# A change to a kernel

A Trainium2 kernel in raw Bass. Each change is traced through the code before it is run; then its result is given, and at the end why.

## The inputs

From the reference program:

~~~python
D_MODEL = 1024
BATCH = 1
SEQ = 256
DEPTH = 2
CHUNK = 64
N_A_LAYERS = DEPTH // 2
N_B_LAYERS = DEPTH - N_A_LAYERS
N_DENSE_LAYERS = (DEPTH + 1) // 2
N_MOE_LAYERS = DEPTH // 2
A_HEADS = 8
A_HEAD_DIM = D_MODEL // A_HEADS
A_WIDTH = A_HEADS * A_HEAD_DIM
A_CONV = 4
A_IN_COLS = 4 * A_WIDTH + 2 * A_HEADS
B_Q_HEADS = 16
B_KV_HEADS = 4
B_HEAD_DIM = 64
B_GROUP = B_Q_HEADS // B_KV_HEADS
WINDOW = 128
WINDOW_CHUNKS = WINDOW // CHUNK
BAND = (WINDOW_CHUNKS + 1) * CHUNK
REL_BUCKETS = 32
REL_MAX_DIST = 128
D_FF = 2816
N_EXPERTS = 8
TOP_K = 2
D_FF_EXPERT = 3584
MOE_BLOCK = 256
EPS = 1e-6
kernel_name = "hybrid_yoco_deltanet_swa_sink_moe"
_drawn_inputs = setup_inputs
def setup_inputs(seed: int = 0) -> dict:
    key = jax.random.key(seed)
    ks = iter(jax.random.split(key, 32))
    f32 = jnp.float32
    def nrm(shape, scale):
        return jax.random.normal(next(ks), shape, f32) * scale
    def gain(shape):
        return 1.0 + nrm(shape, 0.02)
    dt = jnp.exp(jax.random.uniform(next(ks), (N_A_LAYERS, A_HEADS), f32,
                                    math.log(1e-3), math.log(1e-1)))
    return {
        "x": nrm((BATCH, SEQ, D_MODEL), 1.0),
        "attn_norm_w": gain((DEPTH, D_MODEL)),
        "ffn_norm_w": gain((DEPTH, D_MODEL)),
        "a_w_in": nrm((N_A_LAYERS, D_MODEL, A_IN_COLS), D_MODEL ** -0.5),
        "a_conv_w": nrm((N_A_LAYERS, A_CONV, 3 * A_WIDTH), A_CONV ** -0.5),
        "a_a_log": jnp.log(jax.random.uniform(next(ks), (N_A_LAYERS, A_HEADS), f32, 1.0, 16.0)),
        "a_dt_bias": dt + jnp.log(-jnp.expm1(-dt)),
        "a_onorm_w": gain((N_A_LAYERS, A_HEAD_DIM)),
        "a_w_out": nrm((N_A_LAYERS, A_WIDTH, D_MODEL), A_WIDTH ** -0.5),
        "kv_norm_w": gain((D_MODEL,)),
        "w_kv": nrm((D_MODEL, 2 * B_KV_HEADS * B_HEAD_DIM), D_MODEL ** -0.5),
        "b_w_q": nrm((N_B_LAYERS, D_MODEL, B_Q_HEADS * B_HEAD_DIM), D_MODEL ** -0.5),
        "b_sinks": nrm((N_B_LAYERS, B_Q_HEADS), 0.5),
        "b_w_o": nrm((N_B_LAYERS, B_Q_HEADS * B_HEAD_DIM, D_MODEL), (B_Q_HEADS * B_HEAD_DIM) ** -0.5),
        "rel_bias": nrm((REL_BUCKETS, B_Q_HEADS), 0.5),
        "ffn_w_gate": nrm((N_DENSE_LAYERS, D_MODEL, D_FF), D_MODEL ** -0.5),
        "ffn_w_up": nrm((N_DENSE_LAYERS, D_MODEL, D_FF), D_MODEL ** -0.5),
        "ffn_w_down": nrm((N_DENSE_LAYERS, D_FF, D_MODEL), D_FF ** -0.5),
        "moe_router": nrm((N_MOE_LAYERS, D_MODEL, N_EXPERTS), D_MODEL ** -0.5),
        "moe_w_gate": nrm((N_MOE_LAYERS, N_EXPERTS, D_MODEL, D_FF_EXPERT), D_MODEL ** -0.5),
        "moe_w_up": nrm((N_MOE_LAYERS, N_EXPERTS, D_MODEL, D_FF_EXPERT), D_MODEL ** -0.5),
        "moe_w_down": nrm((N_MOE_LAYERS, N_EXPERTS, D_FF_EXPERT, D_MODEL), D_FF_EXPERT ** -0.5),
        "final_norm_w": gain((D_MODEL,)),
    }
def setup_inputs(seed=0):
    import zlib
    import numpy as np
    out = dict(_drawn_inputs(seed))
    spreads = {}
    factors = {'kv_norm_w': 4.477, 'b_sinks': 40.213, 'final_norm_w': 7.971}
    for name, (base, spread) in spreads.items():
        noise = np.random.default_rng([zlib.crc32(name.encode()), seed]).standard_normal(out[name].shape)
        drawn = base * np.exp(spread * noise) if base else spread * noise
        out[name] = __import__('jax').numpy.asarray(drawn.astype(out[name].dtype))
    for name, factor in factors.items():
        out[name] = (out[name] * factor).astype(out[name].dtype)
    return out
~~~

## The kernel

This version passes the check below. Parts that the changes do not touch are left out, as marked.

~~~python
import math
from contextlib import ExitStack
import numpy as np
import concourse.bass as bass
from concourse import mybir
F32 = mybir.dt.float32
F32R = mybir.dt.float32r
I32 = mybir.dt.int32
U32 = mybir.dt.uint32
ALU = mybir.AluOpType
ACT = mybir.ActivationFunctionType
AX = mybir.AxisListType
P = 128
T, D = 256, 1024
NT, KT = T // P, D // P
# ... lines 16 to 18 left out
JP = H // 2
# ... lines 20 to 26 left out
FF, FS = 2816, 256
E, TOPK = 8, 2
FE, ES = 3584, 512
NF, NE = FF // FS, FE // ES
# ... lines 31 to 85 left out
        self.eng, self.sem, self.base, self.n = eng, sem, 0, 0
# ... lines 87 to 96 left out
def trunk(nc, ins, consts, cat, out):
    ctx = ExitStack()
    with ctx:
        def sb(name, shape, dt=F32):
            return ctx.enter_context(nc.sbuf_tensor(name, shape, dt))
        def sem(name):
            return ctx.enter_context(nc.semaphore(name))
# ... lines 104 to 107 left out
        h = sb("h", [P, NT, D])
# ... lines 109 to 112 left out
        xn_space = sb("xn_space", [P, NT * D + 16])
        xn = nc.alloc_sbuf_tensor_at("xn", [P, NT, D], F32, offset=xn0)
        rows = [sb(f"norm_row{k}", [P, D]) for k in range(2)]
# ... lines 116 to 122 left out
        ws0 = -(-nc.sbuf_base // 64) * 64
        ws = nc.alloc_sbuf_tensor_at("ws", [P, 28672], F32, offset=ws0)
        def rounded(name, words, at):
            return nc.alloc_sbuf_tensor_at(name, [P, words], F32R, offset=at)
        whi = [rounded(f"weights_hi{k}", 4096, ws0 + 4 * o_) for k, o_ in enumerate((20480, 16384, 8192))]
        wlo = [rounded(f"weights_lo{k}", 4096, ws0 + 4 * o_) for k, o_ in enumerate((24576, 12288, 4096))]
        first_chunk = nc.alloc_sbuf_tensor_at("first_chunk", [P, KT * ES], F32, offset=ws0 + 4 * 24576)
        qhi = [rounded(f"qkv_hi{k}", 4096, ws0 + 4 * o_) for k, o_ in enumerate((11776, 16896))]
        qlo = [rounded(f"qkv_lo{k}", 4096, slot0 + 4 * k * KT * 512) for k in range(3)]
        x0h = rounded("qkv_x_hi", KT * T, ws0 + 4 * 24064)
        x0l = rounded("qkv_x_lo", KT * T, xn0)
        last_hi = rounded("last_down_hi", 2048, ws0 + 4 * 18432)
        last_lo = rounded("last_down_lo", 2048, ws0 + 4 * 10240)
        last_hTh = rounded("last_hidden_hi", 512, ws0 + 4 * 14336)
        last_hTl = rounded("last_hidden_lo", 512, ws0 + 4 * 22528)
        hTh = rounded("hidden_hi", 512, ws0 + 4 * 1024)
        hTl = rounded("hidden_lo", 512, ws0 + 4 * 1536)
        end_hTh = rounded("end_hidden_hi", 512, xn0 + 4 * D)
# ... lines 141 to 146 stand in the diff
        xn_rows = nc.dram_tensor("xn_rows", (T + P, D), F32, kind="Internal").ap()
        h_rows = nc.dram_tensor("h_rows", (T + P, D), F32, kind="Internal").ap()
        bias_rows = nc.dram_tensor("bias_rows", (QH, RELS + 1), F32, kind="Internal")
        def K(name):
            o, n = cat[name]
# ... lines 152 to 162 left out
        def rstd_of(k):
            return k if k < 3 else k - 1
# ... lines 165 to 168 left out
        g8 = [view(s, 0, KT, 512) for s in slot]
        d4 = [view(s, 0, 4, D) for s in slot]
# ... lines 171 to 197 left out
        gT = xn[:, :, :].rearrange("p t (h c) -> p (t h) c", c=T)
# ... lines 199 to 211 left out
        PT = view(ws, 2304, T)
        ye = view(ws, 2560, D)
        sel = view(ws, 3584, NT, E)
        slot_rhs = view(ws, 3600, NT, 2)
        xg_e = xn[:, 0, :]
        ss = view(sm, 352, 5, NT, 2)
        rs = view(sm, 12, 6, NT)
# ... lines 219 to 256 left out
        wi = view(sm, 640, NT, ITEMS + 2)
        posc = view(sm, 690, NT)
        wcur = view(sm, 692, NT)
        half = view(sm, 694, 2)
        den2 = view(sm, 696, NT, 1)
# ... lines 262 to 268 stand in the diff
        s_xta, s_xtv = sem("s_xta"), sem("s_xtv")
        s_xth, s_xtl = sem("s_xth"), sem("s_xtl")
        q_hi, q_lo, q_lop, s_x0h, s_x0l = (sem(n) for n in ("q_hi", "q_lo", "q_lop", "s_x0h", "s_x0l"))
        s_h = sem("s_h")
        w_hi = [sem(f"w_hi{k}") for k in range(3)]
# ... lines 274 to 303 left out
        m_P, m_gath, m_X, m_Pt, m_PT = (sem(n) for n in ("m_P", "m_gath", "m_X", "m_Pt", "m_PT"))
        m_Xl = sem("m_Xl")
        s_rows, m_slot, m_next, m_now = (sem(n) for n in ("s_rows", "m_slot", "m_next", "m_now"))
        s_hback = sem("s_hback")
        m_rows, m_added, m_turn, m_free = (sem(n) for n in ("m_rows", "m_added", "m_turn", "m_free"))
        m_g, m_u, m_t, m_d = (sem(n) for n in ("m_g", "m_u", "m_t", "m_d"))
# ... lines 310 to 316 stand in the diff
        w_in, conv_w = ins["a_w_in"], ins["a_conv_w"]
        NATIVE = {0: 0, 2: 1, 4: 2}
        first_gate = view(slot[1], KT * FS, KT, FS)
        class Mlp:
            def __init__(self, g, u, t, d, act, hid, hT, hTl, first, cols):
                self.g, self.u, self.t, self.d, self.act, self.hid, self.hT, self.hTl = g, u, t, d, act, hid, hT, hTl
                self.first, self.cols = first, cols
        ffn = Mlp(f_g, f_u, f_t, f_d, f_act, f_hid, f_hT, f_hTl, 0, KT * FS)
# ... lines 325 to 330 stand in the diff
        block = ctx.enter_context(nc.Block())
        def cols(w, c0, n):
            return w[:, c0:c0 + n].rearrange("(k p) n -> p k n", p=P)
        @block.sync
        def _(sp):
            sp.dma_start(h[:, :, :], ins["x"][0].rearrange("(t p) d -> p t d", p=P)).then_inc(s_x, 16)
            def load(k, dst, src, free=None, count=0):
                if free is not None:
                    sp.wait_ge(free, count)
                sp.dma_start(dst, src).then_inc(loaded[k], 16)
            sp.wait_ge(s_const, 16)
# ... lines 342 to 348 stand in the diff
                elif c < 9:
                    load(c % 3, g8[c % 3], cols(w, c0, 512), s_proj, 4 * (c - 3) + 4)
                else:
                    load(c % 3, g8[c % 3], cols(w, c0, 512), s_gate_mm, 2)
            wg, wu, wd = ins["ffn_w_gate"][0], ins["ffn_w_up"][0], ins["ffn_w_down"][0]
            gf = [view(s, 0, KT, FS) for s in slot]
            df = view(slot[2], 0, 2, D)
            def ffn_gu(k, w, s, free, count):
                load(k, gf[k], w[:, bass.ds(s * FS, FS)].rearrange("(k p) n -> p k n", p=P), free, count)
# ... lines 358 to 364 stand in the diff
            with sp.Fori(2, NF) as s:
                ffn_gu(0, wg, s, w_lo[0], 2 * s)
                ffn_gu(1, wu, s, w_lo[1], 2 * s)
                ffn_d(s - 1, w_lo[2], 2 * s - 2)
            ffn_d(NF - 1, w_lo[2], 2 * NF - 2)
            load(0, g8[0], cols(ins["w_kv"], 0, 512), w_lo[0], 2 * NF)
            load(1, g8[1], cols(ins["b_w_q"][0], 0, 512), w_lo[1], 2 * NF)
            load(2, g8[2], cols(ins["b_w_q"][0], 512, 512), w_lo[2], 2 * NF)
            mg, mu, md = ins["moe_w_gate"][0], ins["moe_w_up"][0], ins["moe_w_down"][0]
            sp.wait_ge(f_g, NF)
            sp.dma_start(view(first_chunk, 0, KT, ES), cols(mg[0], 0, ES)).then_inc(s_first, 16)
            load(0, g8[0], cols(ins["b_w_o"][0], 0, 512), s_vmm2, 2)
            load(1, g8[1], cols(ins["b_w_o"][0], 512, 512), s_qmm, 2)
            load(2, d4[2], md[0][0:ES, :].rearrange("(k p) n -> p k n", p=P), s_qmm, 4)
            load(0, g8[0], cols(mg[0], ES, ES), s_aw, 3)
            load(1, g8[1], cols(mu[0], 0, ES), s_aw, 4)
            for t in range(NT):
                sp.wait_ge(s_h, 8 + 2 * t + 2)
                sp.dma_start(h_rows[t * P:(t + 1) * P, :], h[:, t, :]).then_inc(s_rows, 16)
            sp.dma_start(h_rows[T:T + P, :], h[:, 0, :]).then_inc(s_rows, 16)
            for t in range(NT):
                sp.wait_ge(s_xn, 4 * 3 + 2 * t + 2)
                sp.dma_start(xn_rows[t * P:(t + 1) * P, :], xn[:, t, :]).then_inc(s_rows, 16)
            sp.dma_start(xn_rows[T:T + P, :], xn[:, 0, :]).then_inc(s_rows, 16)
            load(1, g8[1], cols(mu[0], ES, ES), w_lo[1], 2 * NF + 2)
            sp.wait_ge(s_items, 1)
            n_more = sp.value_load(n_item[0:1, 0:1], min_val=E - 1, max_val=ITEMS - 1)
            def e_load(i, e, e1, last):
                def gu(k, w, x, f, s):
                    load(k, g8[k], w[bass.ds(x, 1), :, bass.ds(f * ES, ES)].rearrange("e (k p) n -> p (e k) n", p=P),
# ... lines 395 to 399 left out
                with sp.Fori(2, NE) as f:
                    gu(0, mg, e, f, i * NE + f)
                    gu(1, mu, e, f, i * NE + f)
                    dn(f - 1, i * NE + (f - 1))
                if not last:
                    gu(0, mg, e1, 0, i * NE + NE)
                    gu(1, mu, e1, 0, i * NE + NE)
                if last:
                    load(0, d4[0],
                         md[bass.ds(e, 1), (NE - 1) * ES:FE, :].rearrange("e (k p) n -> p (e k) n", p=P),
                         w_lo[0], i * (2 * NE) + (2 * NE + 2 * NF))
                else:
                    dn(NE - 1, i * NE + (NE - 1))
                if not last:
                    gu(0, mg, e1, 1, i * NE + (NE + 1))
                    gu(1, mu, e1, 1, i * NE + (NE + 1))
                    load(2, d4[2],
                         md[bass.ds(e1, 1), 0:ES, :].rearrange("e (k p) n -> p (e k) n", p=P),
                         w_lo[2], i * (2 * NE) + (2 * NE + 2 * NF))
            with sp.Fori(0, n_more) as i:
                e = sp.value_load(e_item[0:1, bass.ds(i, 1)], min_val=0, max_val=E - 1)
                e1 = sp.value_load(e_item[0:1, bass.ds(i + 1, 1)], min_val=0, max_val=E - 1)
                e_load(i, e, e1, False)
            e = sp.value_load(e_item[0:1, bass.ds(n_more, 1)], min_val=0, max_val=E - 1)
# ... lines 424 to 430 stand in the diff
        @block.gpsimd
        def _(pool):
            link = Chain(pool, pch)
            pool.dma_start(alog, ins["a_a_log"][0:1, :].to_broadcast([P, H])).then_inc(s_small, 16)
            pool.dma_start(dtb, ins["a_dt_bias"][0:1, :].to_broadcast([P, H])).then_inc(s_small, 16)
# ... lines 436 to 445 left out
            def norm_rstd(k):
                r = rstd_of(k)
                for t in range(NT):
                    pool.wait_ge(s_ss, 4 * r + (t + 3 if k == 5 else 2 * t + 2))
                    a = rs[:, r, t:t + 1]
                    link(pool.tensor_scalar(a, ss[:, r, t, 0:1], ss[:, r, t, 1:2], EPS, ALU.add, ALU.add))
                    pool.tensor_tensor(a, a, half2[:, 0:1], ALU.pow).then_inc(s_rstd, 1)
            pool.wait_ge(s_const, 16)
            norm_rstd(0)
            for c in range(6):
                pool.wait_ge(q_hi, 2 * c + 2 if c else 1)
                w_ = slice(2048, 4096) if c else slice(0, 2048)
                pool.tensor_tensor(qlo[c % 3][:, w_], slot[c % 3][:, w_], qhi[(c + 1) % 2][:, w_].bitcast(F32),
                                   ALU.subtract).then_inc(q_lop, 1)
# ... lines 460 to 481 left out
            pool.sem_inc(m_free, 1)
# ... lines 483 to 485 left out
            with pool.Fori(0, n_more) as i:
# ... lines 487 to 491 left out
                pool.wait_ge(m_y, i * 2 + 2)
                pool.wait_ge(m_now, i + 1)
                pool.sem_inc(m_turn, 1)
                pool.indirect_dma_start(out=h_rows[:, :],
                                        out_offset=bass.IndirectOffsetOnAxis(ap=slot_row[1][:, 0:1], axis=0),
                                        in_=ye, in_offset=None, compute_op=ALU.add).then_inc(m_added, 16)
                pool.wait_ge(m_added, i * 16 + 16)
                pool.sem_inc(m_free, 1)
# ... lines 500 to 502 left out
        def _(act):
# ... lines 504 to 506 left out
            def row_load(k):
                if k >= 4:
                    act.wait_ge(s_xn, 4 * (k - 4) + 4)
                act.dma_start(rows[k % 2][:, :], names[k].to_broadcast([P, D])).then_inc(s_row[k % 2], 16)
            def square(k, t, q, h_done=None, count=0):
                if h_done is not None:
                    act.wait_ge(h_done, count)
                act.activation(sq_junk[:, 2 * t + q, :], h[:, t, q * 512:(q + 1) * 512], ACT.Square, scale=D ** -0.5,
                               accum_out=ss[:, rstd_of(k), t, q:q + 1]).then_inc(s_ss, 1)
# ... lines 516 to 519 left out
            def turned(k, groups=range(4)):
                if k not in NATIVE:
                    for g in groups:
                        t, q = divmod(g, 2)
                        act.wait_ge(s_tp, 4 * rstd_of(k) + g + 1)
                        act.activation(view(xth, 0, KT, T)[:, 4 * q:4 * q + 4, t * P:(t + 1) * P],
                                       bank[6 + q][:, :].rearrange("p (a b) -> p a b", b=P),
                                       ACT.Copy).then_inc(s_xth, 1)
                    return
                for g in (g for g in groups if g % 2 == 0):
                    act.wait_ge(s_tp, 4 * rstd_of(k) + g + 1)
                    act.activation(xt[:, 0:4, (g // 2) * P:(g // 2 + 1) * P],
                                   bank[6][:, :].rearrange("p (a b) -> p a b", b=P), ACT.Copy).then_inc(s_xta, 1)
            def q_round(c, j):
# ... lines 534 to 537 left out
                w_ = slice(2048 * j, 2048 * j + 2048)
                act.activation(qhi[(c + 1) % 2][:, w_], slot[c % 3][:, w_], ACT.Copy).then_inc(q_hi, 1)
            sq_junk = view(ws, 0, 4, 512)
            n0 = cat["minus_half"][0] + cat["minus_half"][1]
            act.dma_start(cst[:, 0:n0], consts[:, 0:n0]).then_inc(s_const, 16)
            row_load(0)
            act.dma_start(convrow[0:96, :], conv_w[0].rearrange("j (t c) -> (j t) c", c=P)).then_inc(s_cwin, 16)
            act.dma_start(wtail, w_in[0][:, 4 * D:4 * D + 16].rearrange("(k p) n -> p k n", p=P)).then_inc(s_tlin, 16)
            for t in range(NT):
# ... lines 547 to 553 stand in the diff
                act.wait_ge(s_xta, t + 1)
                act.wait_ge(s_xtv, t + 1)
                act.activation(view(x0h, 0, KT, T)[:, :, t * P:(t + 1) * P], xt[:, :, t * P:(t + 1) * P],
                               ACT.Copy).then_inc(s_x0h, 1)
            def conv_silu(n):
# ... lines 559 to 562 left out
            def first_tap(n):
# ... lines 564 to 573 left out
                act.activation(conv[:, n % 2, :], bank[n % 4][:, 0:T], ACT.Copy,
                               scale=cw[:, 72 + ct:73 + ct]).then_inc(s_tap, 1)
# ... lines 576 to 582 left out
            act.activation(beta, tail[:, :, 0:JP], ACT.Exp, scale=-1.0).then_inc(s_bexp, 1)
# ... lines 584 to 614 left out
            for lv in range(1, LEVELS):
                for g in range(2):
                    n = 2 * lv + g
                    act.wait_ge(s_X, n + 1)
                    act.activation(xs[:, g * 8:(g + 1) * 8, :], bank[g][:, :].rearrange("p (a b) -> p a b", b=C),
                                   ACT.Copy).then_inc(s_xs, 1)
            for g in range(2):
                act.wait_ge(s_wmm, g + 1)
                for par in range(2):
                    act.activation(wT[:, 8 * g:8 * g + 8, par, :], bank[2 + par][:, :].rearrange("p (a b) -> p a b", b=C),
                                   ACT.Copy).then_inc(s_w, 1)
# ... lines 626 to 629 left out
            for n in range(1, NC):
# ... lines 631 to 634 left out
                for j in range(JP):
                    a = act.activation(o2[:, j, :], bank[2][:, j * DH:(j + 1) * DH], ACT.Copy,
                                       scale=egq[:, n * JP + j:n * JP + j + 1])
# ... lines 638 to 641 left out
            def w_round(m, k, s, freed=None, count=0, to=None):
                n = m.cols // 2
# ... lines 644 to 646 left out
                if freed is not None:
                    act.wait_ge(freed, count)
                for j in range(2):
                    act.activation(hi[:, j * n:(j + 1) * n], slot[k][:, j * n:(j + 1) * n],
                                   ACT.Copy).then_inc(w_hi[k], 1)
# ... lines 652 to 658 stand in the diff
            squares(1, s_h, 0, [1])
            turned(1, (2, 3))
            row_load(4)
            row_load(5)
            def silu(m, s, first=False):
# ... lines 664 to 667 left out
            def hid_round(m, s, to=hTh):
                act.wait_ge(m.t, s + 1)
                act.activation(to[:, :], bank[2][:, :], ACT.Copy).then_inc(m.hT, 1)
            def f_hid_round(s, last=False):
                act.wait_ge(f_hid, s + 1)
                if not last:
                    act.wait_ge(f_d, s)
                act.activation((last_hTh if last else hTh)[:, :], hid, ACT.Copy).then_inc(f_hT, 1)
            def rounds(m, s, extra=None, more=True, down=True, between=None, last=False):
# ... lines 677 to 681 left out
                if more or last:
# ... lines 683 to 705 left out
            def fold(i):
                act.wait_ge(loaded[i], 16 * (PRE_A[i] + 1))
                for kt in range(KT):
                    a = act.activation(g8[i][:, kt, :], g8[i][:, kt, :], ACT.Copy, scale=wcol[min(i, 1)][:, kt:kt + 1])
# ... lines 710 to 719 left out
            act.activation(kN.rearrange("p a b -> p (a b)"), bank[0][:, :], ACT.Copy).then_inc(s_kT, 1)
            kT4 = kT2.rearrange("p (j par) t -> p j par t", par=2)
            own, other = (view(bank[b], 0, 2, T) for b in (0, 1))
            for par in range(2):
                act.activation(kT4[par * C:par * C + C, :, par, :], own[par * C:par * C + C, :, :], ACT.Copy)
            act.wait_ge(s_kmm, 2)
            for par in range(2):
                a = act.activation(kT4[C - par * C:P - par * C, :, par, :], other[C - par * C:P - par * C, :, :],
                                   ACT.Copy)
            a.then_inc(s_kT, 1)
            def queries(g):
                act.wait_ge(s_qmm, g + 1)
                act.activation(qT2[:, 2 * g:2 * g + 2, :], bank[3 + g % 2][:, :].rearrange("p (a b) -> p a b", b=T),
                               ACT.Copy, scale=HD ** -0.5).then_inc(s_qT, 1)
# ... lines 734 to 747 left out
            for g in range(PAIRS // 2):
                for n in range(NC):
# ... lines 750 to 755 left out
                    if nk == 1 or w == P:
                        act.activation(dst[0:w, 0:2 * nk, :], src[0:w, 0:2 * nk, :], ACT.Copy).then_inc(s_pTc, 2)
                    else:
                        act.activation(dst[:, 0:2, :], src[:, 0:2, :], ACT.Copy).then_inc(s_pTc, 1)
                        act.activation(dst[0:w, 2:4, :], src[0:w, 2:4, :], ACT.Copy).then_inc(s_pTc, 1)
# ... lines 761 to 764 left out
            act.wait_ge(s_first, 16)
            for j in range(2):
                w_ = slice(2048 * j, 2048 * j + 2048)
                act.activation(whi[0][:, w_], first_chunk[:, w_], ACT.Copy).then_inc(w_hi[0], 1)
# ... lines 769 to 772 left out
            act.activation(gt[:, :, 1], gt[:, :, 1], ACT.Exp).then_inc(s_ge, 1)
            w_round(moe, 1, 0)
            def gathered(n):
                for q in range(2):
                    act.wait_ge(m_gath, n * 2 + (q + 1))
# ... lines 778 to 790 stand in the diff
                s0 = i * NE
                rounds(moe, s0 + 1)
                rounds(moe, s0 + 2, extra=turned_back if last else None)
                with act.Fori(3, NE - 1) as f:
                    rounds(moe, s0 + f)
                rounds(moe, s0 + (NE - 1), between=None if last else lambda: gathered(i + 1), more=not last,
                       down=not last, last=last)
                if not last:
                    rounds(moe, s0 + NE, extra=lambda: out_half(i))
# ... lines 800 to 806 left out
            with act.Fori(0, n_more) as i:
                e_pass(i, False)
            e_pass(n_more, True)
            hid_round(moe, n_more * NE + (NE - 1), end_hTh)
            out_half(n_more, True)
# ... lines 812 to 817 stand in the diff
            def norm_x(k, t):
                r = rstd_of(k)
                if t == 0 and k != 2:
                    dve.wait_ge(s_row[k % 2], 16 * (k // 4 + 1))
                dve.wait_ge(s_rstd, 2 * r + t + 1)
                if k == 2:
                    for q in range(2):
                        c = slice(q * 512, (q + 1) * 512)
                        dve.tensor_scalar(xn[:, t, c], h[:, t, c], rs[:, r, t:t + 1], None, ALU.mult).then_inc(s_xn, 1)
                    return
                for q in range(2):
                    c = slice(q * 512, (q + 1) * 512)
                    dve.scalar_tensor_tensor(out=xn[:, t, c], in0=h[:, t, c], scalar=rs[:, r, t:t + 1],
                                             in1=rows[k % 2][:, c], op0=ALU.mult, op1=ALU.mult).then_inc(s_xn, 1)
            def norm_xn(k):
                for t in range(NT):
                    norm_x(k, t)
            def turned(k, tiles=range(NT)):
                for g in (2 * t + 1 for t in tiles):
                    dve.wait_ge(s_tp, 4 * rstd_of(k) + g + 1)
                    dve.tensor_copy(xt[:, 4:8, (g // 2) * P:(g // 2 + 1) * P],
                                    bank[7][:, :].rearrange("p (a b) -> p a b", b=P)).then_inc(s_xtv, 1)
            norm_xn(0)
            turned(0)
            def q_rest(c, j):
                dve.wait_ge(q_hi, 2 * c + j + 1)
                w_ = slice(2048 * j, 2048 * j + 2048)
                dve.tensor_tensor(qlo[c % 3][:, w_], slot[c % 3][:, w_], qhi[(c + 1) % 2][:, w_].bitcast(F32),
                                  ALU.subtract).then_inc(q_lo, 1)
            for t in range(NT):
                dve.wait_ge(s_x0h, t + 1)
                v = lambda x: view(x, 0, KT, T)[:, :, t * P:(t + 1) * P]
                dve.tensor_tensor(v(x0l), xt[:, :, t * P:(t + 1) * P], v(x0h).bitcast(F32),
                                  ALU.subtract).then_inc(s_x0l, 1)
# ... lines 852 to 875 left out
            for hp in range(2):
                r = slice(hp * C, hp * C + C)
# ... lines 878 to 888 left out
            for hp in range(2):
                r = slice(hp * C, hp * C + C)
# ... lines 891 to 909 left out
            for g in range(4):
# ... lines 911 to 921 left out
                us = slice(4 * g, 4 * g + 4)
# ... lines 923 to 930 left out
            for b in range(4):
                dve.wait_ge(s_gram, b + 1)
                us = slice(4 * b, 4 * b + 4)
# ... lines 934 to 941 left out
            for g in range(2):
                us = slice(8 * g, 8 * g + 8)
                link(dve.tensor_tensor(tT[:, us, :], eye, um[0][:, us, :], ALU.subtract))
            for g in range(4):
                dve.wait_ge(s_kvt, g + 5)
                us = slice(4 * g, 4 * g + 4)
                dve.tensor_tensor(vb[:, us, :], bank[[5, 7][g % 2]][:, :].rearrange("p (a b) -> p a b", b=DH),
                                  wide(bf[:, us], DH), ALU.mult).then_inc(s_kvs, 1)
            for lv in range(LEVELS):
                for g in range(2):
                    us = slice(8 * g, 8 * g + 8)
                    if lv == 0:
                        dve.wait_ge(s_X, g + 1)
                        dve.tensor_tensor(tm[:, us, :], eye, bank[g][:, :].rearrange("p (a b) -> p a b", b=C),
                                          ALU.subtract).then_inc(s_T, 1)
                    else:
                        dve.wait_ge(s_DD, 2 * (lv - 1) + g + 1)
                        if lv < LEVELS - 1:
                            t_ = half_cols(tm[:, us, :], lv, 0)
                            link(dve.tensor_tensor(t_, t_, half_cols(bank[2 + g][:, :].rearrange("p (a b) -> p a b", b=C),
                                                                     lv, 0), ALU.subtract))
                        t_ = half_cols(tT[:, us, :], lv, 1)
                        dve.tensor_tensor(t_, t_, half_cols(bank[[4, 6][g]][:, :].rearrange("p (a b) -> p a b", b=C),
                                                            lv, 1), ALU.subtract).then_inc(s_T, 1)
# ... lines 966 to 981 left out
            def scale_out(n):
                us = slice(n * JP, n * JP + JP)
# ... lines 984 to 986 left out
            def gate_out(n):
                tok = slice(n * C, n * C + C)
# ... lines 989 to 992 left out
            for n in range(1, NC):
                for hf in range(2):
                    js = slice(2 * hf, 2 * hf + 2)
                    dve.wait_ge(s_vmm, 2 * (n - 1) + hf + 1)
                    dve.tensor_tensor(vnew[:, js, :], u[:, n * JP + 2 * hf:n * JP + 2 * hf + 2, :],
                                      bank[hf][:, 0:2 * DH].rearrange("p (a b) -> p a b", b=DH),
                                      ALU.subtract).then_inc(s_v, 1)
                if n < NC - 1:
                    for hf in range(2):
                        dve.wait_ge(s_smm, 2 * n + hf + 1)
                        for j in range(2 * hf, 2 * hf + 2):
                            for hp in range(2):
                                c0 = 32 + 16 * hp + n * JP + j
# ... lines 1006 to 1025 left out
            def add_half(t, q, sem_in, base, banks):
                dve.wait_ge(sem_in, base + 2 * t + q + 1)
                hs = h[:, t, q * 512:q * 512 + 512]
                dve.tensor_tensor(hs, hs, bank[banks[2 * t + q]][:, :], ALU.add).then_inc(s_h, 1)
# ... lines 1030 to 1033 left out
            def w_rest(m, k, s, hi=None, to=None):
                n = m.cols // 2
                hi, to = (whi[k], wlo[k]) if to is None else (hi, to)
                for j in range(2):
                    dve.wait_ge(w_hi[k], s * 2 + (2 * m.first + j + 1))
                    c = slice(j * n, j * n + n)
                    dve.tensor_tensor(to[:, c], slot[k][:, c], hi[:, c].bitcast(F32),
                                      ALU.subtract).then_inc(w_lo[k], 1)
# ... lines 1042 to 1044 left out
            def x_rest(t):
                for q in range(2):
                    dve.wait_ge(s_xth, 2 * t + q + 1)
                    v = lambda x: view(x, 0, KT, T)[:, 4 * q:4 * q + 4, t * P:(t + 1) * P]
                    dve.tensor_tensor(v(xtl), bank[6 + q][:, :].rearrange("p (a b) -> p a b", b=P),
                                      v(xth).bitcast(F32), ALU.subtract).then_inc(s_xtl, 1)
# ... lines 1051 to 1054 left out
            for j in range(2):
                dve.wait_ge(w_hi[0], j + 1)
                dve.tensor_tensor(view(wlo[0], 1024 * j, 4, FS), first_gate[:, 4 * j:4 * j + 4, :],
                                  view(whi[0], 1024 * j, 4, FS).bitcast(F32), ALU.subtract).then_inc(w_lo[0], 1)
# ... lines 1059 to 1069 left out
            def hid_rest(m, s, hi=hTh, to=hTl):
                dve.wait_ge(m.hT, s + 1)
                dve.tensor_tensor(to[:, :], bank[2][:, :], hi[:, :].bitcast(F32), ALU.subtract).then_inc(m.hTl, 1)
            def f_hid_rest(s, hi=hTh, to=hTl):
                dve.wait_ge(f_hT, s + 1)
                dve.wait_ge(f_hid, s + 1)
                dve.tensor_tensor(to[:, :], hid, hi[:, :].bitcast(F32), ALU.subtract).then_inc(f_hTl, 1)
            def rests(m, s, extra=None, more=True, down=True, between=None, last=False):
# ... lines 1078 to 1084 left out
                if last:
# ... lines 1086 to 1126 left out
            def masked_scores(g):
# ... lines 1128 to 1130 left out
                for n in range(NC):
# ... lines 1132 to 1134 left out
                    for j in range(2):
                        r, c0 = 2 * n + j, score_at[n][1] + j * L
                        i_ = dve.tensor_tensor_reduce(out=sc[b][:, r, k0:k1], in0=bank[score_at[n][0]][:, c0:c0 + L],
                                                      in1=bias[:, 2 * g + j, b0:b0 + L], scale=1.0,
# ... lines 1139 to 1167 left out
            link(dve.memset(wcur, 0.0))
            for j in range(2):
                dve.wait_ge(w_hi[0], 2 * NF + j + 1)
                w_ = slice(2048 * j, 2048 * j + 2048)
                dve.tensor_tensor(wlo[0][:, w_], first_chunk[:, w_], whi[0][:, w_].bitcast(F32),
                                  ALU.subtract).then_inc(w_lo[0], 1)
            def top_two(t):
                dve.wait_ge(s_log, t + 1)
                dve.wait_ge(s_rstd, 2 * rstd_of(4) + t + 1)
                link(dve.tensor_scalar(logit[:, t, :], bank[4][:, t * 8:t * 8 + 8], rs[:, rstd_of(4), t:t + 1], None,
# ... lines 1178 to 1194 left out
            dve.tensor_tensor(gt[:, :, 1], top8[:, :, 1], top8[:, :, 0], ALU.subtract).then_inc(s_gd, 1)
# ... lines 1196 to 1201 left out
            dve.tensor_tensor(slot_rhs[:, :, 0], K("token"), pos[:, :, 0], ALU.subtract).then_inc(m_P, 1)
# ... lines 1203 to 1211 left out
            def one_hot(n):
# ... lines 1213 to 1216 left out
                dve.tensor_tensor(slot_rhs[:, :, 0], K("token"), posc, ALU.subtract).then_inc(m_P, 1)
# ... lines 1218 to 1222 left out
            def advance(i):
                dve.wait_ge(m_free, i + 1)
# ... lines 1225 to 1228 left out
            def gathered(n):
                for q in range(2):
                    dve.wait_ge(m_X, n * 2 + (q + 1))
                    c = slice(q * 512, (q + 1) * 512)
                    dve.tensor_tensor(xel[:, c], bank[5 + q][:, :], xeh[:, c].bitcast(F32),
                                      ALU.subtract).then_inc(m_Xl, 1)
            def scattered(n, half_):
                if half_ == 0:
                    dve.wait_ge(s_hback, 16)
                    link(dve.tensor_copy(wcur, wi[:, :, bass.ds(n, 1)].rearrange("p a b -> p (a b)")))
                for t in range(NT):
# ... lines 1240 to 1253 stand in the diff
                def second():
                    advance(i)
                    slots(i + 1)
                rests(moe, s0 + 1, extra=None if last else lambda: one_hot(i + 1))
                rests(moe, s0 + 2, extra=None if last else second)
                with dve.Fori(3, NE - 1) as f:
                    rests(moe, s0 + f)
                rests(moe, s0 + (NE - 1), between=None if last else lambda: gathered(i + 1), more=not last,
                      down=not last, last=last)
                if not last:
                    rests(moe, s0 + NE, extra=lambda: out_half(i))
# ... lines 1265 to 1295 left out
                e_pass(i, False)
            link.end(n_more)
            e_pass(n_more, True)
            hid_rest(moe, n_more * NE + (NE - 1), end_hTh, end_hTl)
            out_half(n_more, True)
# ... lines 1301 to 1307 stand in the diff
            def turn(k, tiles=range(NT)):
                for t in tiles:
                    for q in range(2):
                        if k == 4:
                            pe.wait_ge(s_h, 8 + 2 * t + q + 1)
                        else:
                            pe.wait_ge(s_xn, 4 * k + 2 * t + q + 1)
# ... lines 1315 to 1318 left out
                        for j in range(4):
                            kt = 4 * q + j
                            m = pe.transpose(bank[6 + q][:, j * P:(j + 1) * P],
                                             (h if k == 4 else xn)[:, t, kt * P:(kt + 1) * P], ident)
# ... lines 1323 to 1347 left out
            def product(dst, ah, al, bh, bl, start, stop):
                pe.matmul(dst, ah, bh, start=start, stop=False, skip_group_check=True)
                pe.matmul(dst, ah, bl, start=False, stop=False, skip_group_check=True)
                return pe.matmul(dst, al, bh, start=False, stop=stop, skip_group_check=True)
            def qkv_tile(c, j, half):
                wh, wl = view(qhi[(c + 1) % 2], 0, KT, 512), view(qlo[c % 3], 0, KT, 512)
                xh_, xl_ = view(x0h, 0, KT, T), view(x0l, 0, KT, T)
                col = slice(j * P, (j + 1) * P)
# ... lines 1356 to 1374 left out
            def gate(c, t):
# ... lines 1376 to 1379 left out
                for hh in range(2):
                    for kt in range(KT):
                        m = pe.matmul(b[:, hh * T:hh * T + T], g8[c % 3][:, kt, (2 * t + hh) * P:(2 * t + hh + 1) * P],
# ... lines 1383 to 1426 left out
            for b in range(4):
                for j in range(JP):
                    for hp in range(2):
                        c = slice(hp * C, hp * C + C)
# ... lines 1431 to 1454 left out
            for lv in range(LEVELS):
                for g in range(2):
# ... lines 1457 to 1459 left out
                    for j in range(8):
                        for par in range(2):
                            r = slice(par * C, par * C + C)
# ... lines 1463 to 1467 left out
                for g in range(2):
                    pe.wait_ge(s_xs, 2 * (lv - 1) + g + 1)
                    us = slice(8 * g, 8 * g + 8)
# ... lines 1471 to 1473 left out
                    for j in range(8):
                        for par in range(2):
                            r = slice(par * C, par * C + C)
# ... lines 1477 to 1483 left out
            def chunk_tail(n, new):
                for hf in range(2):
# ... lines 1486 to 1489 left out
                    for j in range(2 * hf, 2 * hf + 2):
                        for hp in range(2):
                            r, (b, c0) = slice(hp * C, hp * C + C), (added_to[hf][hp], j % 2) if n else (5 + 2 * hp, j)
# ... lines 1493 to 1646 left out
            for t in range(NT):
# ... lines 1648 to 1652 left out
                tok = slice(t * P, (t + 1) * P)
                for j in range(2):
                    for kt in range(KT):
                        m = pe.matmul(bank[0][:, j * T + t * P:j * T + (t + 1) * P], g8[0][:, kt, j * P:(j + 1) * P],
                                      xt[:, kt, tok], start=kt == 0, stop=kt == KT - 1, skip_group_check=True)
# ... lines 1658 to 1662 left out
                for kt in range(KT):
                    m = pe.matmul(vm[:, 0:T], xt[:, kt, tok],
                                  g8[0][:, kt, KVH * HD:2 * KVH * HD], start=kt == 0, stop=kt == KT - 1)
# ... lines 1666 to 1670 left out
            def query(g):
# ... lines 1672 to 1676 left out
                for j in range(2):
                    c = slice((2 * (g % 2) + j) * P, (2 * (g % 2) + j + 1) * P)
                    for kt in range(KT):
                        m = pe.matmul(bank[3 + g % 2][:, j * T:(j + 1) * T], g8[k][:, kt, c], xt[:, kt, :],
                                      start=kt == 0, stop=kt == KT - 1)
                m.then_inc(s_qmm, 1)
            def scores(g):
                pe.wait_ge(s_qT, g + 1)
                for n in range(NC):
                    k0, k1 = max(0, n - 2) * C, (n + 1) * C
                    L, (b, c0) = k1 - k0, score_at[n]
                    if g and n != 1:
                        pe.wait_ge(s_scb, 4 * (g - 1) + max(n, 1) + 1)
                    for j in range(2):
                        for hp in range(2):
                            r = slice(hp * C, hp * C + C)
                            m = pe.matmul(bank[b][r, c0 + j * L:c0 + (j + 1) * L], qT2[r, 2 * g + j, n * C:(n + 1) * C],
# ... lines 1694 to 1727 left out
            def merge(t, kts, halves=range(2)):
                first, last = kts[0] == 0, kts[-1] == KT - 1
                for q in halves:
                    if first:
                        pe.wait_ge(loaded[q], 16 * (PRE_A[q] + 2))
                    for kt in kts:
                        m = pe.matmul(bank[2 * t + q][:, :], oT[:, kt, t * P:(t + 1) * P], g8[q][:, kt, :],
                                      start=first and kt == kts[0], stop=last and kt == kts[-1],
                                      skip_group_check=True)
                    if last:
# ... lines 1738 to 1780 left out
            pe.matmul(bank[4][:, 0:16], K("before"), sel.rearrange("p a b -> p (a b)"), start=True, stop=False,
                      skip_group_check=True)
            pe.matmul(bank[4][:, 8:16], K("ones"), sel[:, 0, :], start=False, stop=True,
                      skip_group_check=True).then_inc(s_posmm, 1)
            pe.matmul(bank[3][:, 0:8], K("ones"), sel[:, 1, :], start=False, stop=True)
            def first_gather():
                pe.wait_ge(s_xn, 4 * 3 + 4)
                for q in range(2):
                    for j in range(4):
                        kt = 4 * q + j
                        for t in range(NT):
                            m = pe.matmul(bank[5 + q][:, j * P:(j + 1) * P], xn[:, t, kt * P:(kt + 1) * P],
# ... lines 1793 to 1803 left out
                for q in range(2):
                    for j in range(4):
                        kt = 4 * q + j
                        m = pe.transpose(bank[5 + q][:, j * P:(j + 1) * P], xg_e[:, kt * P:(kt + 1) * P], ident)
                    m.then_inc(m_gath, 1)
# ... lines 1809 to 1822 stand in the diff
                    m = pe.transpose(bank[7][:, t * P:(t + 1) * P], Pm[:, t, :], ident)
                m.then_inc(m_Pt, 1)
            eh, el = view(xeh, 0, KT, P), view(xel, 0, KT, P)
            def e_proj(k, s, done, free=None, rows=None):
# ... lines 1827 to 1829 left out
                for kt in range(KT):
                    if kt % 4 == 0 and rows is not None:
                        pe.wait_ge(rows, kt // 4 + 1)
# ... lines 1833 to 1842 left out
            def e_last(s):
                pe.wait_ge(m_hTl, s + 1)
                wh, wl = view(whi[0], 0, 4, D), view(wlo[0], 0, 4, D)
                for q in range(2):
                    for j in range(4):
                        if j % 2 == 0:
                            pe.wait_ge(w_lo[0], s * 2 + (2 + 2 * NF + j // 2 + 1))
                        c, b = slice(j * P, (j + 1) * P), slice(q * 512, (q + 1) * 512)
                        m = product(bank[3 + q][:, :], end_hTh[:, c], end_hTl[:, c], wh[:, j, b], wl[:, j, b],
                                    False, j == 3)
                    m.then_inc(m_d, 1)
            def e_down(s, start, stop, between=None):
                k = 2
                pe.wait_ge(m_hTl, s + 1)
                wh, wl = view(whi[k], 0, 4, D), view(wlo[k], 0, 4, D)
                for j in range(4):
# ... lines 1859 to 1862 left out
                    for q in range(2):
                        c, b = slice(j * P, (j + 1) * P), slice(q * 512, (q + 1) * 512)
                        m = product(bank[3 + q][:, :], hTh[:, c], hTl[:, c], wh[:, j, b], wl[:, j, b],
                                    start and j == 0, stop and j == 3)
                m.then_inc(m_d, 1)
# ... lines 1868 to 1874 left out
            def e_pass(i, last):
                s0 = i * NE
                def second():
                    if last:
# ... lines 1879 to 1883 left out
                with pe.Fori(3, NE - 1) as f:
                    e_step(s0 + f)
                if last:
                    e_step(s0 + (NE - 1), inside=lambda: e_turn(s0 + (NE - 1)))
                    e_last(s0 + (NE - 1))
                else:
                    e_step(s0 + (NE - 1), lambda: turn_rows(i))
                if not last:
                    pe.wait_ge(m_Xl, i * 2 + 4)
                    e_step(s0 + NE, stop=True)
# ... lines 1894 to 1896 left out
            e_proj(0, 0, m_g, rows=m_Xl)
# ... lines 1898 to 1903 left out
            for half_ in range(2):
                scatter(n_more, half_)
def kernel(**inputs):
# ... lines 1907 to 1917 left out
    out = nc.dram_tensor("out", (1, T, D), F32, kind="ExternalOutput").ap()
    trunk(nc, aps, consts, at, out)
    return run(nc, [arrays], core_ids=[0]).results[0]["out"]
~~~

## The check

Each version is built for the chip and then run in the instruction-level simulator with its race detector on. The run must end, and the outputs must be finite and agree with the reference within bounds. A version can fail by a data race, a semaphore race, a deadlock, NaN or inf, wrong values, a read of memory that it has not written, or a refusal by the build. The simulator fills memory that was never written with NaN and refuses most reads of bytes that still belong to an earlier tile.

## Change 1, to the kernel above

~~~diff
--- before.py
+++ after.py
@@ -141,6 +141,9 @@
         end_hTl = rounded("end_hidden_lo", 512, xn0 + 4 * (D + 512))
         xth = rounded("x_hi", KT * T, xt0)
         xtl = rounded("x_lo", KT * T, ws0 + 4 * 2048)
+        y_hi = rounded("y_hi", 512, ws0 + 4 * 16384)
+        y_lo = rounded("y_lo", 512, ws0 + 4 * 12288)
+        PTr = rounded("scatter_ones", T, ws0 + 4 * 2304)
         xeh = rounded("expert_x_hi", KT * P, xt0)
         xel = rounded("expert_x_lo", KT * P, xt0 + 4 * KT * P)
         bank = [ctx.enter_context(nc.psum_tensor(f"bank{k}", [P, 512], F32)) for k in range(8)]
@@ -262,7 +265,7 @@
         cnt = view(sm, 700, 8)
         cntx = view(sm, 708, 8)
         s_const, s_small, s_relb = sem("s_const"), sem("s_small"), sem("s_relb")
-        s_x, s_w0 = sem("s_x"), sem("s_w0")
+        s_x, s_first_g = sem("s_x"), sem("s_first_g")
         s_row = [sem("s_row0"), sem("s_row1")]
         loaded = [sem(f"loaded{k}") for k in range(3)]
         s_ss, s_rstd, s_xn, s_tp = sem("s_ss"), sem("s_rstd"), sem("s_xn"), sem("s_tp")
@@ -310,7 +313,7 @@
         m_hTl = sem("m_hTl")
         m_act, m_hid, m_hT, m_y, m_sc, m_h = (sem(n) for n in ("m_act", "m_hid", "m_hT", "m_y", "m_sc", "m_h"))
         s_out = sem("s_out")
-        s_first, s_first_f = sem("s_first"), sem("s_first_f")
+        s_first, s_xa = sem("s_first"), sem("s_xa")
         PRE = [3, 3, 3]
         PRE_A = [n + NF for n in PRE]
         PRE_M = [PRE_A[0] + 1, PRE_A[1] + 2, PRE_A[2] + 1]
@@ -325,6 +328,7 @@
         moe = Mlp(m_g, m_u, m_t, m_d, m_act, m_hid, m_hT, m_hTl, NF, KT * ES)
         turned_to = (5, 7, 6, 1)
         added_to = ((5, 7), (6, 3))
+        scatter_at = (5, 6, 0, 1)
         score_at = [(0, 0), (0, 128), (1, 0), (2, 0)]
         def half_cols(ap, lv, odd):
             return ap.rearrange("p u (a two b) -> p u a two b", two=2, b=1 << lv)[:, :, :, odd, :]
@@ -342,7 +346,7 @@
             for c in range(10):
                 w, c0 = (w_in[0], 512 * COLS[c]) if c < 8 else (ins["a_w_out"][0], 512 * (c - 8))
                 if c == 0:
-                    sp.dma_start(g8[0][:, 0:4, :], cols(w[0:D // 2], c0, 512)).then_inc(s_w0, 16)
+                    sp.dma_start(g8[0][:, 0:4, :], cols(w[0:D // 2], c0, 512)).then_inc(s_first_g, 16)
                     load(0, g8[0][:, 4:8, :], cols(w[D // 2:D], c0, 512))
                 elif c < 3:
                     load(c, g8[c], cols(w, c0, 512))
@@ -358,7 +362,7 @@
             def ffn_d(s, free, count):
                 load(2, df, wd[bass.ds(s * FS, FS), :].rearrange("(k p) n -> p k n", p=P), free, count)
             ffn_gu(1, wu, 0, s_wmm, 2)
-            sp.dma_start(first_gate, cols(wg, 0, FS)).then_inc(s_first_f, 16)
+            sp.dma_start(first_gate, cols(wg, 0, FS)).then_inc(s_first_g, 16)
             ffn_gu(1, wu, 1, w_lo[1], 2)
             ffn_d(0, s_wo_mm, 3)
             ffn_gu(0, wg, 1, s_wo_mm, 4)
@@ -424,7 +428,7 @@
             e_load(n_more, e, e, True)
             for t in range(NT):
                 for q in range(2):
-                    sp.wait_ge(s_xn, 4 * 4 + 2 * t + q + 1)
+                    sp.wait_ge(*((s_xn, 4 * 4 + NT + t + 1), (s_xa, t + 1))[q])
                     sp.dma_start(out[0, t * P:(t + 1) * P, q * 512:(q + 1) * 512],
                                  xn[:, t, q * 512:(q + 1) * 512]).then_inc(s_out, 16)
             sp.wait_ge(s_out, 16 * 2 * NT)
@@ -547,7 +551,7 @@
                 for q in range(2):
                     square(0, t, q, s_x, 16)
             turned(0, (0, 1))
-            act.wait_ge(s_w0, 16)
+            act.wait_ge(s_first_g, 16)
             act.activation(qhi[1][:, 0:2048], slot[0][:, 0:2048], ACT.Copy).then_inc(q_hi, 1)
             turned(0, (2, 3))
             for t in range(NT):
@@ -652,7 +656,7 @@
             squares(1, s_h, 0, [0])
             w_round(ffn, 1, 0)
             turned(1, (0, 1))
-            act.wait_ge(s_first_f, 16)
+            act.wait_ge(s_first_g, 32)
             for j in range(2):
                 act.activation(view(whi[0], 1024 * j, 4, FS), first_gate[:, 4 * j:4 * j + 4, :],
                                ACT.Copy).then_inc(w_hi[0], 1)
@@ -778,13 +782,16 @@
                     act.activation(xeh[:, q * 512:(q + 1) * 512], bank[5 + q][:, :], ACT.Copy).then_inc(m_X, 1)
             def turned_back():
                 act.wait_ge(m_Pt, 1)
-                act.activation(PT, bank[7][:, 0:T], ACT.Copy).then_inc(m_PT, 1)
+                act.activation(PTr[:, :], bank[7][:, 0:T], ACT.Copy).then_inc(m_PT, 1)
             def out_half(i, last=False):
                 act.wait_ge(m_d, i * NE + NE)
-                act.wait_ge(m_free, i + 1)
                 if last:
-                    act.activation(ye[:, 0:512], bank[3][:, :], ACT.Copy).then_inc(m_PT, 1)
+                    act.activation(y_hi[:, :], bank[3][:, :], ACT.Copy).then_inc(m_PT, 1)
+                    act.wait_ge(m_free, i + 1)
+                    act.wait_ge(m_d, i * NE + (NE + 1))
+                    act.activation(ye[:, 512:D], bank[4][:, :], ACT.Copy).then_inc(m_PT, 1)
                 else:
+                    act.wait_ge(m_free, i + 1)
                     act.wait_ge(m_now, i + 1)
                     act.activation(ye[:, 0:512], bank[3][:, :], ACT.Copy, scale=w_now).then_inc(m_y, 1)
             def e_pass(i, last):
@@ -812,6 +819,11 @@
             for q in range(2):
                 for t in range(NT):
                     square(5, t, q, m_h, 2 * q + t + 1)
+            for t in range(NT):
+                act.wait_ge(s_xn, 4 * 4 + t + 1)
+                act.wait_ge(s_rstd, 2 * rstd_of(5) + t + 1)
+                act.activation(xn[:, t, 512:D], xn[:, t, 512:D], ACT.Copy,
+                               scale=rs[:, rstd_of(5), t:t + 1]).then_inc(s_xa, 1)
         @block.vector
         def _(dve):
             link = Chain(dve, vch)
@@ -1240,14 +1252,14 @@
                     q = 2 * half_ + t
                     dve.wait_ge(m_sc, q + 1)
                     hs = h[:, t, half_ * 512:half_ * 512 + 512]
-                    dve.scalar_tensor_tensor(out=hs, in0=bank[5 + q % 2][:, :], scalar=wcur[:, t:t + 1], in1=hs,
+                    dve.scalar_tensor_tensor(out=hs, in0=bank[scatter_at[q]][:, :], scalar=wcur[:, t:t + 1], in1=hs,
                                              op0=ALU.mult, op1=ALU.add).then_inc(m_h, 1)
             def out_half(i, last=False):
-                dve.wait_ge(m_d, i * NE + (NE + 1 if last else NE))
                 if last:
-                    dve.wait_ge(m_free, i + 1)
-                    dve.tensor_copy(ye[:, 512:D], bank[4][:, :]).then_inc(m_y, 1)
+                    dve.wait_ge(m_PT, 2)
+                    dve.tensor_tensor(y_lo[:, :], bank[3][:, :], y_hi[:, :].bitcast(F32), ALU.subtract).then_inc(m_y, 1)
                 else:
+                    dve.wait_ge(m_d, i * NE + NE)
                     dve.tensor_scalar(ye[:, 512:D], bank[4][:, :], w_now, None, ALU.mult).then_inc(m_y, 1)
             def e_pass(i, last):
                 s0 = i * NE
@@ -1301,7 +1313,14 @@
             for half_ in range(2):
                 scattered(n_more + 1, half_)
             dve.wait_ge(m_h, 4)
-            norm_xn(5)
+            dve.wait_ge(s_row[1], 16 * 2)
+            for t in range(NT):
+                dve.tensor_tensor(xn[:, t, 512:D], h[:, t, 512:D], rows[1][:, 512:D], ALU.mult).then_inc(s_xn, 1)
+            r = rstd_of(5)
+            for t in range(NT):
+                dve.wait_ge(s_rstd, 2 * r + t + 1)
+                dve.scalar_tensor_tensor(out=xn[:, t, 0:512], in0=h[:, t, 0:512], scalar=rs[:, r, t:t + 1],
+                                         in1=rows[1][:, 0:512], op0=ALU.mult, op1=ALU.mult).then_inc(s_xn, 1)
         @block.tensor
         def _(pe):
             ident = K("ident")
@@ -1809,14 +1828,16 @@
             def scatter(i, half_):
                 if half_ == 0:
                     pe.wait_ge(m_PT, 2)
+                    pe.wait_ge(m_y, i * 2 + 1)
+                    for t in range(NT):
+                        b, c = bank[scatter_at[t]][:, :], slice(t * P, (t + 1) * P)
+                        pe.matmul(b, PTr[:, c], y_hi[:, :], start=True, stop=False, skip_group_check=True)
+                        pe.matmul(b, PTr[:, c], y_lo[:, :], start=False, stop=True, skip_group_check=True).then_inc(m_sc, 1)
                 else:
-                    pe.wait_ge(m_y, i * 2 + 1)
-                for t in range(NT):
-                    q = 2 * half_ + t
-                    if half_:
-                        pe.wait_ge(m_h, q - 1)
-                    pe.matmul(bank[5 + q % 2][:, :], PT[:, t * P:(t + 1) * P], ye[:, half_ * 512:(half_ + 1) * 512],
-                              start=True, stop=True).then_inc(m_sc, 1)
+                    pe.wait_ge(m_PT, 3)
+                    for t in range(NT):
+                        pe.matmul(bank[scatter_at[2 + t]][:, :], PT[:, t * P:(t + 1) * P], ye[:, 512:D],
+                                  start=True, stop=True).then_inc(m_sc, 1)
             def turn_back(i):
                 pe.wait_ge(m_next, i * 2 + 2)
                 for t in range(NT):
~~~

### Trace

1. Hunks in order.
 - New F32R tensors: `y_hi` (ws words 16384..16895), `y_lo` (12288..12799), `PTr` (2304..2559, the bytes of `PT`).
 - `s_w0` and `s_first_f` become one `s_first_g`; act waits for 16, later for 32.
 - `s_xa` is new.
 - `scatter_at = (5, 6, 0, 1)` names PSUM banks.
 - The output DMAs wait on `s_xn` 18+t+1 for the left half and on `s_xa` t+1 for the right.
 - `turned_back` writes `PTr`.
 - Act's last `out_half` writes `y_hi` from bank 3, then `ye[:, 512:D]` from bank 4.
 - Act gains an in-place scaling of `xn[:, t, 512:D]`.
 - DVE's `scattered` reads the new banks; its last `out_half` writes `y_lo`.
 - DVE's `norm_xn(5)` is replaced by four instructions.
 - PE `scatter` uses hi/lo matmuls for half 0 and loses its `m_h` waits.

2. `s_first_g`: can the wait for 16 be met by parts of two DMAs? The second DMA stands on the SP queue behind `ffn_gu(1, wu, 0, s_wmm, 2)`, whose wait must pass first. `s_wmm` comes from the recurrence products, which need the qkv projections. These need `q_hi` from the activation that act issues just after `act.wait_ge(s_first_g, 16)`. So the second transfer is issued only after the first wait has passed. The wait for 32 needs both in full. No mixed count exists.

3. `y_hi` placement. Words 16384..16895 lie at the start of `whi[1]` (16384..20479), and `y_lo` at the start of `wlo[1]` (12288..16383). Can the last up-projection still read them? Act writes `y_hi` after `m_d >= i*NE + NE`. In the last pass `e_down` gives NE-1 = 6 increments (`m.then_inc` once per call), and `e_last` gives one per `q`, so the value NE = 7 is reached at the end of `q = 0`. `e_last` begins with `pe.wait_ge(m_hTl, s + 1)` for the last step, whose hidden values derive from that up-projection. PE's last read of `whi[1]` and `wlo[1]` is therefore complete. DVE's read of `whi[1]` in `w_rest` fed the same projection. The last pass has `more=not last`, so no next up chunk is to be rounded there; the body of `rounds` is left out. `e_last` itself reads `whi[0]` (20480..24575) and `wlo[0]` (24576..28671), both disjoint.

4. Bank 3. At `m_d` = 7 the group in bank 3 is finished, its last product having `stop` with j == 3. PE goes on to bank 4. Act reads bank 3, then increments `m_PT`. DVE waits `m_PT` 2 and reads bank 3. Do two engines meet in it? The increment is on the activation, so act's read is complete. Act's next PSUM read is bank 4, after `m_d` reaches NE+1 = 8, when PE has left it. The removed DVE wait on `m_d` is covered by act's own.

5. `m_PT` counts: `turned_back` gives 1, `y_hi` 2, `ye` 3, all from act in order. DVE waits 2, PE half 0 waits 2, and PE half 1 waits 3. The first increment comes at step s0+2 of the last pass, well ahead. `m_y`: each earlier pass gives 2 (act one, DVE one), so n_more passes give 2*n_more, and DVE's `y_lo` makes 2*n_more+1. PE waits `i * 2 + 1` with i = n_more. With n_more = 7 that is 15, which only `y_lo` can supply.

6. Is `ye[:, 512:D]` free when act writes it? The earlier accumulate DMA reads `ye`. Pool waits `m_added` and then increments `m_free`; with its initial increment this reaches n_more+1. Act still waits `m_free` i+1 before that write. `y_hi` is written earlier but lies outside `ye` (2560..3583), so its write ahead of that wait is harmless. No cycle appears: Pool's loop needs nothing from the final pass.

7. Operand legality. Half 0 multiplies F32R `PTr[:, c]` (128 by 128) with F32R `y_hi` or `y_lo` (128 by 512) into one fp32 bank. Both operands were written as F32R by act or DVE. DVE's `tensor_tensor` has one PSUM input and one SBUF input, which is legal. Half 1 is plain fp32 with `PT` and `ye`. `PT` is now never written under its own name. Does half 1 read unwritten bytes? `PT = view(ws, 2304, T)` and `PTr` at `ws0 + 4 * 2304` with T words are the same 1024 bytes. One-hot entries 0 and 1 survive rounding exactly, so the fp32 reading is right. `m_PT` 3 implies the write.

8. Values of half 0: `start=True` on `y_hi`, then `start=False` on `y_lo` into the same bank with no other group there. The first clears and sets the bits, and the second adds. The sum is y as split in two parts, close to fp32. `m_sc` is put on the second product only: 1 and 2 for half 0, 3 and 4 for half 1. DVE waits q+1 = 1..4 and reads banks 5, 6, 0, 1, which agrees with `scatter_at[2 + t]`.

9. The removed waits on `m_h` in PE were there because banks 5 and 6 were reused. Now q = 2 and 3 write banks 0 and 1. Could these still be read? The exact banks of `e_proj` are left out. Whatever gate and up results are there were consumed by act and DVE for the last hidden tile. That tile had to pass through the transpose, `m_hT` and `m_hTl` before `e_last`, and PE issues the scatter after it. Banks 5 and 6 held the last gather, consumed before the projections by `m_X` and `m_Xl`. While PE writes bank 6, DVE reads bank 5; while PE writes 0 or 1, DVE reads 5, 6 or the other one. No shared bank.

10. Final norm. `s_xn` receives 4 each for k = 0, 1, 2, 4, giving 16; for k = 4 PE transposes `h`. DVE then gives 17 and 18 for right halves t = 0, 1, and 19 and 20 for left halves. Act waits 17+t: t=0 at 17, t=1 at 18. SP waits `4*4 + NT + t + 1` = 19, 20 for left halves. These match. `s_xa` 1 and 2 follow the scaling for the right halves.

11. Does the scaling race with DVE? DVE's later writes are to columns 0:512 and act's to 512:D, so they are disjoint. `rs[:, 4, t]` is ready at `s_rstd` 8+t+1, which act waits for; Pool's wait `4*r + t + 3` matches squares ordered q outer, t inner. Act issues all squares before these waits, so Pool cannot starve. h*w then *rstd equals the former product up to rounding. The row wait 32 on `s_row[1]` equals the former `16 * (5 // 4 + 1)`.

12. Is `xn` free for DVE's early product? `xn[:, 1, 512:D]` overlays `end_hTl`, read by `e_last`. DVE waits `m_h` 4, which follows PE's scatter, hence `e_last`. `h` is complete by that same wait, its increments being attached to DVE's four updates. `xg_e` in `xn[:, 0, :]` was read by PE transposes before the last pass. Act's squares write ws words 0..2047, clear of `PT`, `ye` and `y_hi`.

13. Weighing. Nothing above fails. The riskiest new access is the reuse of `whi[1]`/`wlo[1]` and banks 0 and 1; `pe.wait_ge(m_hTl, s + 1)` in `e_last` closes it. A residual doubt lies in left-out users of those regions during the last pass. The forecast is a pass.

Verdict before the run: it passes the check (chance of passing: 88 in 100).

### Result

The version read memory that it had not written, or went out of bounds.

~~~text
RuntimeError: Attempt to read data for sbuf tensor ws_54 (id: 25) accessed memory that's potentially conflicting with
  - scatter_ones_81 (line 126, 
~~~

## Trying a fix

The message says that a read through `ws_54` (id 25) touched bytes potentially conflicting with `scatter_ones_81`; it is cut after that name's `line 126, `. `PTr` is `scatter_ones`, 256 words from ws word 2304. `PT = view(ws, 2304, T)` names the same bytes. Change 1 made `turned_back` write `PTr[:, :]`, so they then belong to `scatter_ones`, but half 1 of `scatter` still multiplies by `PT`. Step 7 compared addresses and values, not the owning tensor. Half 1 has to read fp32 through the tensor last written, as `y_hi[:, :].bitcast(F32)` does. A second copy into `PT` would overwrite what half 0 reads. The printed uses of `y_hi`, `y_lo` and `ye` show no such slip.

~~~diff
--- before.py
+++ after.py
@@ -1837,5 +1837,5 @@
                     pe.wait_ge(m_PT, 3)
                     for t in range(NT):
-                        pe.matmul(bank[scatter_at[2 + t]][:, :], PT[:, t * P:(t + 1) * P], ye[:, 512:D],
+                        pe.matmul(bank[scatter_at[2 + t]][:, :], PTr[:, t * P:(t + 1) * P].bitcast(F32), ye[:, 512:D],
                                   start=True, stop=True).then_inc(m_sc, 1)
             def turn_back(i):
~~~

The fp32 product now reads `scatter_ones` through its own tensor, with both operands still fp32 and the one-hot entries exact. `m_PT` 3 follows the write of `PTr`, so no wait or count changes and no space is added. The run stopped at this read, so later parts are untested: banks 0 and 1, and the in-place scaling of `xn`. Their printed waits hold, so a pass is likely. Chance of passing: 90 in 100.

The patched version passed the check.

The run confirms that the owning name lets half 1 through; the patched version was not run on a chip. The patch quiets the check: the same bytes are multiplied as before, nothing is given up. "A second copy into `PT` would overwrite what half 0 reads" holds only for a copy made before half 0's products end. By the printed uses of `PT`, redefining it as `PTr[:, :].bitcast(F32)` should mend it too; that was not run, and left-out lines may use `PT`.

## Why change 1 failed

The stated check refuses most reads of bytes that still belong to another tensor; equal addresses and a satisfied wait do not lift that. Before the change `turned_back` wrote `PT` and both halves read `PT`, all through `ws`. Only the checker objects: by the code, half 1 reads the same 1024 bytes per partition under either name, ordered after act's write by `pe.wait_ge(m_PT, 3)`. Neither was run on a chip.

The trace in hindsight. Step 7 went wrong. It asked "Does half 1 read unwritten bytes?" and closed the question with "the same 1024 bytes" and "`m_PT` 3 implies the write". That shows that the bytes are present and ordered, not that the reader's tensor owns them.

Four printed lines were enough: `PT` is a view of `ws`, `PTr` is made by `rounded` as its own tensor, `turned_back` was moved from `PT` to `PTr[:, :]`, and the `else` branch of `scatter` kept `PT`.

Step 13's "Nothing above fails" is false for the same reason; it named the weight regions and banks 0 and 1 as the riskiest access and passed over the alias found in step 7. The counts in steps 5, 8 and 10 hold when recounted.

To carry over. When a change moves a write to a new tensor laid over old bytes, list every reader of the old name. Under this simulator, which refuses most reads of bytes that still belong to another tensor, each should read through the tensor that last wrote the bytes, with a bitcast if the dtype differs, even where address and semaphore order are right.
